# Start-up reordering: split norm-gain loading, staged x loads, and input-block transposes interleaved with the first projection steps

A Trainium2 kernel in raw Bass, reviewed for correctness before it was run.

## The reference

~~~python
import jax, jax.numpy as jnp
from jax import lax
import numpy as np
D_MODEL = 2048
BATCH = 1
SEQ = 256
DEPTH = 2
CHUNK = 64
N_HEADS = 16
HEAD_DIM = D_MODEL // N_HEADS
D_FF = -(-8 * D_MODEL // (3 * 256)) * 256
N_A = DEPTH // 2
N_B = DEPTH - N_A
Q_BLOCK = 128
EPS = 1e-6
kernel_name = "fox_yoco_stickbreaking_hybrid"
def rmsnorm(x, g):
    xf = x.astype(jnp.float32)
    y = xf * lax.rsqrt(jnp.mean(xf * xf, axis=-1, keepdims=True) + EPS) * g.astype(jnp.float32)
    return y.astype(x.dtype)
def split_heads(t):
    b, s, _ = t.shape
    return t.reshape(b, s, N_HEADS, HEAD_DIM).transpose(0, 2, 1, 3)
def merge_heads(o):
    b, h, s, d = o.shape
    return o.transpose(0, 2, 1, 3).reshape(b, s, h * d)
def to_blocks(t):
    b, h, s, d = t.shape
    return t.reshape(b, h, s // Q_BLOCK, Q_BLOCK, d).transpose(2, 0, 1, 3, 4)
def from_blocks(t):
    nb, b, h, q, d = t.shape
    return t.transpose(1, 2, 0, 3, 4).reshape(b, h, nb * q, d)
def forgetting_attention(q, k, v, log_f):
    b, h, s, _ = q.shape
    nb = s // Q_BLOCK
    c = jnp.cumsum(log_f, axis=-1)
    c_blocks = c.reshape(b, h, nb, Q_BLOCK).transpose(2, 0, 1, 3)
    key_pos = jnp.arange(s)
    scale = HEAD_DIM ** -0.5
    def block(args):
        q_blk, c_blk, i = args
        q_pos = i * Q_BLOCK + jnp.arange(Q_BLOCK)
        logits = jnp.einsum('bhqd,bhkd->bhqk', q_blk, k,
                            preferred_element_type=jnp.float32) * scale
        logits = logits + c_blk[..., :, None] - c[..., None, :]
        mask = key_pos[None, :] <= q_pos[:, None]
        logits = jnp.where(mask, logits, -jnp.inf)
        p = jax.nn.softmax(logits, axis=-1)
        return jnp.einsum('bhqk,bhkd->bhqd', p.astype(v.dtype), v)
    out = lax.map(block, (to_blocks(q), c_blocks, jnp.arange(nb)))
    return from_blocks(out)
def stick_breaking_attention(q, k, v):
    s = q.shape[2]
    nb = s // Q_BLOCK
    key_pos = jnp.arange(s)
    scale = HEAD_DIM ** -0.5
    def block(args):
        q_blk, i = args
        q_pos = i * Q_BLOCK + jnp.arange(Q_BLOCK)
        z = jnp.einsum('bhqd,bhkd->bhqk', q_blk, k,
                       preferred_element_type=jnp.float32) * scale
        mask = key_pos[None, :] < q_pos[:, None]
        log_beta = jax.nn.log_sigmoid(z)
        log_1m = jnp.where(mask, jax.nn.log_sigmoid(-z), 0.0)
        suffix = lax.cumsum(log_1m, axis=3, reverse=True) - log_1m
        weights = jnp.where(mask, jnp.exp(log_beta + suffix), 0.0)
        return jnp.einsum('bhqk,bhkd->bhqd', weights.astype(v.dtype), v)
    out = lax.map(block, (to_blocks(q), jnp.arange(nb)))
    return from_blocks(out)
def swiglu(x, w_gate, w_up, w_down):
    return (jax.nn.silu(x @ w_gate) * (x @ w_up)) @ w_down
def setup_inputs(seed: int = 0) -> dict:
    key = jax.random.key(seed)
    ks = jax.random.split(key, 16)
    d = D_MODEL
    f32 = jnp.float32
    nrm = lambda k, shape, fan_in: jax.random.normal(k, shape, f32) * (fan_in ** -0.5)
    return {
        "x": jax.random.normal(ks[0], (BATCH, SEQ, d), f32),
        "attn_norm": 1.0 + 0.02 * jax.random.normal(ks[1], (DEPTH, d), f32),
        "ffn_norm": 1.0 + 0.02 * jax.random.normal(ks[2], (DEPTH, d), f32),
        "a_w_in": nrm(ks[3], (N_A, d, 3 * d + N_HEADS), d),
        "a_b_f": 3.0 + 0.5 * jax.random.normal(ks[4], (N_A, N_HEADS), f32),
        "a_w_out": nrm(ks[5], (N_A, d, d), d),
        "kv_norm": 1.0 + 0.02 * jax.random.normal(ks[6], (d,), f32),
        "w_kv": nrm(ks[7], (d, 2 * d), d),
        "b_w_q": nrm(ks[8], (N_B, d, d), d),
        "b_w_out": nrm(ks[9], (N_B, d, d), d),
        "ffn_w_gate": nrm(ks[10], (DEPTH, d, D_FF), d),
        "ffn_w_up": nrm(ks[11], (DEPTH, d, D_FF), d),
        "ffn_w_down": nrm(ks[12], (DEPTH, D_FF, d), D_FF),
        "final_norm": 1.0 + 0.02 * jax.random.normal(ks[13], (d,), f32),
    }
def reference(x, attn_norm, ffn_norm, a_w_in, a_b_f, a_w_out, kv_norm, w_kv,
              b_w_q, b_w_out, ffn_w_gate, ffn_w_up, ffn_w_down, final_norm):
    d = D_MODEL
    h = x
    k_shared = None
    v_shared = None
    for layer in range(DEPTH):
        hn = rmsnorm(h, attn_norm[layer])
        if layer < N_A:
            proj = hn @ a_w_in[layer]
            q = split_heads(proj[..., :d])
            k = split_heads(proj[..., d:2 * d])
            v = split_heads(proj[..., 2 * d:3 * d])
            f_logit = proj[..., 3 * d:].astype(jnp.float32) + a_b_f[layer].astype(jnp.float32)
            log_f = jax.nn.log_sigmoid(f_logit).transpose(0, 2, 1)
            o = forgetting_attention(q, k, v, log_f)
            h = h + merge_heads(o) @ a_w_out[layer]
        else:
            j = layer - N_A
            q = split_heads(hn @ b_w_q[j])
            o = stick_breaking_attention(q, k_shared, v_shared)
            h = h + merge_heads(o) @ b_w_out[j]
        h = h + swiglu(rmsnorm(h, ffn_norm[layer]), ffn_w_gate[layer],
                       ffn_w_up[layer], ffn_w_down[layer])
        if layer == N_A - 1:
            kv = rmsnorm(h, kv_norm) @ w_kv
            k_shared = split_heads(kv[..., :d])
            v_shared = split_heads(kv[..., d:])
    return rmsnorm(h, final_norm)
_drawn_inputs = setup_inputs
def setup_inputs(seed=0):
    import zlib
    import numpy as np
    out = dict(_drawn_inputs(seed))
    spreads = {}
    factors = {'attn_norm': 4.209, 'ffn_norm': 2.878, 'kv_norm': 4.977, 'final_norm': 2.779}
    for name, (base, spread) in spreads.items():
        noise = np.random.default_rng([zlib.crc32(name.encode()), seed]).standard_normal(out[name].shape)
        drawn = base * np.exp(spread * noise) if base else spread * noise
        out[name] = __import__('jax').numpy.asarray(drawn.astype(out[name].dtype))
    for name, factor in factors.items():
        out[name] = (out[name] * factor).astype(out[name].dtype)
    return out
~~~

## The kernel before

This version passed the check below.

Parts that the change does not touch are left out, as marked.

~~~python
from contextlib import ExitStack
import concourse.bass as bass
from concourse import mybir
F32 = mybir.dt.float32
F32R = mybir.dt.float32r
BF16 = mybir.dt.bfloat16
ALU = mybir.AluOpType
ACT = mybir.ActivationFunctionType
AX_X = mybir.AxisListType.X
P = 128
COLS = 512
KT = 4
RAW = 4
SPLIT = 2
AHEAD = 2
HEADS_G = 4
MASKED = -1e30
EPS = 1e-6
def build(nc, x, attn_norm, ffn_norm, a_w_in, a_b_f, a_w_out, kv_norm, w_kv, b_w_q, b_w_out,
          ffn_w_gate, ffn_w_up, ffn_w_down, final_norm, out):
    _, S, D = x.shape
    NH = a_b_f.shape[1]
    DH = D // NH
    FF = ffn_w_gate.shape[2]
    T = S // P
    KD = D // P
    KF = FF // P
    SCALE = float(DH) ** -0.5
    assert (S, DH, COLS) == (2 * P, P, HEADS_G * DH) and D == 4 * COLS and attn_norm.shape[0] == 2
    NG = NH // HEADS_G
    KG = KD // KT
    NF = FF // COLS
    ND = D // COLS
    DOWN = [KT] * 2 + [3] * 4 + [KT] * 6
    assert sum(DOWN) == KF and len(DOWN) % RAW == 0 and KG % RAW == 0
    QKV_STEPS = 3 * KG
    STEPS = NG * QKV_STEPS + ND * KG + NF * 2 * KG + ND * len(DOWN)
    BLOCKS = 3 * NG + ND + 2 * NF + ND
# ... lines 39 to 41 left out
    OUT_ORDER = [(0, 0), (0, 1), (0, 2), (1, 0), (1, 1), (1, 2), (0, 3), (1, 3)] + \
                [(b, k) for b in range(2, ND) for k in range(KG)]
    TJ_OUT = [ND, 2 * ND + NF + ND + KG]
    TJ_FFN = [TJ_OUT[0] + ND, TJ_OUT[1] + ND]
    TJ_DOWN = TJ_FFN[0] + NF
    TJ_Q = TJ_DOWN + ND
    assert TJ_Q + KG == TJ_OUT[1]
    FIRST_STAGE = 2 * KG + 1
# ... lines 50 to 57 left out
    with ExitStack() as ctx:
        def sb(name, shape, dt, where=None):
            return (where or ctx).enter_context(nc.sbuf_tensor(name, shape, dt))
        def sem(name):
            return ctx.enter_context(nc.semaphore(name))
        res = sb("res", [P, T, D], F32)
        with ExitStack() as last:
            final_gain = sb("final_gain", [P, D], F32, last)
        xT = sb("xT", [P, KD, 2, S], F32R)
        raw = sb("raw", [P, RAW, KT, COLS], F32)
        w_hi = sb("w_hi", [P, SPLIT, KT, COLS], F32R)
        w_lo = sb("w_lo", [P, SPLIT, KT, COLS], F32R)
        mix = sb("mix", [P, T, COLS], F32)
        ident = sb("ident", [P, P], F32)
        ident_b = sb("ident_b", [P, P], BF16)
        mask_q = sb("mask_q", [P, P], BF16)
# ... lines 74 to 76 left out
        neg_ones = sb("neg_ones", [P, P], F32)
        gains = sb("gains", [P, 5, KD], F32)
        sums = sb("sums", [P, 5, T, ND], F32)
        ssq = sb("ssq", [P, 5, T], F32)
        meansq = sb("meansq", [P, 5, T], F32)
        neg_half = sb("neg_half", [P, T], F32)
        rstd = sb("rstd", [P, 5, T], F32)
        row_max = sb("row_max", [P, T], F32)
        neg_max = sb("neg_max", [P, T], F32)
        row_sum = sb("row_sum", [P, T], F32)
        row_inv = sb("row_inv", [P, T], F32)
        with ExitStack() as region:
            oT = sb("oT", [P, NH, 2, S], F32R, region)
            kn = sb("kn", [P, T, COLS], F32, region)
            vn = sb("vn", [P, T, COLS], F32, region)
            qkT = sb("qkT", [P, 2, S], F32, region)
            work0 = sb("work0", [P, 3 * P], F32, region)
            work1 = sb("work1", [P, 3 * P], F32, region)
            probsT = sb("probsT", [P, 3 * P], F32, region)
            with ExitStack() as fox:
                neg_c = sb("neg_c", [P, NH, S], F32, fox)
                gain_rows = sb("gain_rows", [5 * KD, P], F32, fox)
                f_raw = sb("f_raw", [P, KD, NH], F32, fox)
                f_w = sb("f_w", [P, KD, 2, NH], F32R, fox)
                f_bias = sb("f_bias", [P, NH], F32, fox)
                f_part = sb("f_part", [P, T, NH], F32, fox)
                f_logit = sb("f_logit", [P, T, NH], F32, fox)
                f_abs = sb("f_abs", [P, T, NH], F32, fox)
                f_exp = sb("f_exp", [P, T, NH], F32, fox)
                f_log1p = sb("f_log1p", [P, T, NH], F32, fox)
                log_f = sb("log_f", [P, T, NH], F32, fox)
                c_tok = sb("c_tok", [P, T, NH], F32, fox)
                c_row = sb("c_row", [NH, S], F32, fox)
            with ExitStack() as stick:
                xqT = sb("xqT", [P, KD, 2, S], F32R, stick)
        hid = sb("hid", [P, KF, 2, S], F32R)
        c_dram = nc.dram_tensor("c_rows", [NH, S], F32, kind="Internal").ap()
        acc = [[ctx.enter_context(nc.psum_tensor(f"acc{a}{t}", [P, COLS], F32)) for t in range(T)]
               for a in range(2)]
        tr = [ctx.enter_context(nc.psum_tensor(f"tr{a}", [P, COLS], F32)) for a in range(2)]
        ps_s = ctx.enter_context(nc.psum_tensor("ps_s", [P, COLS], F32))
        ps_o = ctx.enter_context(nc.psum_tensor("ps_o", [P, COLS], F32))
        ps_z = [ps_s, tr[1]]
        x_loaded = [sem(f"x_loaded{b}") for b in range(ND)]
        gains_loaded = sem("gains_loaded")
        f_loaded = sem("f_loaded")
        bias_loaded = sem("bias_loaded")
        ident_cleared = sem("ident_cleared")
        ident_ready = sem("ident_ready")
        consts_cleared = sem("consts_cleared")
        consts_ready = sem("consts_ready")
        gain_loaded = sem("gain_loaded")
        gained = sem("gained")
        gains_turned = sem("gains_turned")
        gains_ready = sem("gains_ready")
        raw_loaded = [sem(f"raw_loaded{i}") for i in range(RAW)]
        hi_ready = sem("hi_ready")
        lo_ready = sem("lo_ready")
        slab_done = sem("slab_done")
        acc0_ready = sem("acc0_ready")
# ... lines 137 to 174 left out
        out_t = out[0].rearrange("(t p) d -> p t d", p=P)
        win_t = tiles(a_w_in[0])
        wkv_t = tiles(w_kv)
        wq_t = tiles(b_w_q[0])
# ... lines 179 to 182 left out
        QKV_KINDS = ["qkv", "kqv"]
        def qkv_source(layer, kind):
            if layer == 0:
                return win_t, "qkv".index(kind) * D
            return (wq_t, 0) if kind == "q" else (wkv_t, "kv".index(kind) * D)
        ATTN, FFN, KV = (0, 1), (2, 3), 4
        def cols(i):
            return slice(i * COLS, (i + 1) * COLS)
        def of(i, n=COLS):
            return bass.ds(i * n, n)
        block = ctx.enter_context(nc.Block())
        @block.sync
        def _(sp):
            def load(s, slot, src, kts):
                if not (isinstance(s, int) and s < RAW):
                    sp.wait_ge(lo_ready, s - RAW + 1)
                sp.dma_start(raw[:, slot % RAW, 0:kts, :], src).then_inc(raw_loaded[slot % RAW], 16)
            for b in range(ND):
                sp.dma_start(res[:, :, cols(b)], x_t[:, :, cols(b)]).then_inc(x_loaded[b], 16)
            def qkv_group(layer, g):
                for step in range(QKV_STEPS):
                    src, at = qkv_source(layer, QKV_KINDS[layer][step // KG])
                    k0 = step % KG * KT
                    load(layer * STEPS + g * QKV_STEPS + step, step,
                         src[:, k0:k0 + KT, bass.ds(g * COLS + at, COLS)], KT)
            def ffn_block(layer, j):
                for step in range(2 * KG):
                    src = (gate_t, up_t)[step // KG][layer]
                    k0 = step % KG * KT
                    load(layer * STEPS + at_ffn + j * 2 * KG + step, step,
                         src[:, k0:k0 + KT, of(j)], KT)
            def down_block(layer, b):
                k0 = 0
                for step, kts in enumerate(DOWN):
                    load(layer * STEPS + at_down + b * len(DOWN) + step, step,
                         down_t[layer][:, k0:k0 + kts, of(b)], kts)
                    k0 += kts
            for layer in range(2):
# ... lines 221 to 228 left out
                if layer == 1:
                    sp.wait_ge(slab_done, STEPS + at_down)
                    sp.dma_start(final_gain[:, :], final_norm.partition_broadcast(P)).then_inc(gain_loaded, 16)
                with sp.Fori(1, ND) as b:
                    down_block(layer, b)
# ... lines 234 to 238 left out
        def _(pool):
            pool.memset(ident[:], 0.0).then_inc(ident_cleared, 1)
            pool.wait_ge(ident_cleared, 1)
            pool.affine_select(out=ident[:], in_=ident[:], compare_op=ALU.not_equal, fill=1.0, base=0,
                               pattern=[[-1, P]], channel_multiplier=1).then_inc(ident_ready, 1)
            pool.memset(ident_b[:], 0.0).then_inc(consts_cleared, 1)
# ... lines 245 to 275 left out
            pool.dma_start(neg_c[:, :, :].rearrange("p h s -> p (h s)"),
                           c_dram.rearrange("h s -> (h s)").partition_broadcast(P)).then_inc(neg_c_loaded, 16)
            for n in range(1, 5):
                norm(n)
        @block.scalar
        def _(act):
            def split_hi(s, slot, kts=KT):
                act.wait_ge(raw_loaded[slot % RAW], raw_uses(s, slot))
                if not (isinstance(s, int) and s < SPLIT):
                    act.wait_ge(slab_done, s - SPLIT + 1)
                act.activation(w_hi[:, slot % SPLIT, 0:kts, :], raw[:, slot % RAW, 0:kts, :], ACT.Copy)\
                    .then_inc(hi_ready, 1)
            def raw_uses(s, slot):
                return 16 // RAW * (s - slot % RAW) + 16
            def turn_hi(n, dst, k0, gain=None):
                for a in range(2):
                    act.wait_ge(turned, 2 * n + a + 1)
                    if gain is None:
                        last = act.activation(dst[:, bass.ds(k0 + 2 * a, 2), 0, :],
                                              tr[a][:, :].rearrange("p (k s) -> p k s", k=2), ACT.Copy)
                    else:
                        for i in range(2):
                            last = act.activation(dst[:, k0 + 2 * a + i, 0, :], tr[a][:, of(i, S)],
                                                  ACT.Copy, scale=gains[:, gain, bass.ds(k0 + 2 * a + i, 1)])
                    last.then_inc(turned_hi, 1)
            def squares(n, b):
                for t in range(T):
                    act.activation((ps_o, ps_s)[t][:, :], res[:, t, of(b)], ACT.Square,
                                   accum_out=sums[:, n, t, bass.ds(b, 1)]).then_inc(squares_ready, 1)
            def stage(layer, number, j, g):
                n = layer * NH + g * HEADS_G + j
                if number == 0:
                    act.wait_ge(qk_turned, n + 1)
                    act.activation(qkT[:, :, :].rearrange("p a s -> p (a s)"), tr[0][:, :], ACT.Copy)\
                        .then_inc(qk_copied, 1)
                elif number == 1 and layer == 0:
# ... lines 312 to 323 left out
                elif number == 2:
                    act.wait_ge(probs_turned, n + 1)
                    if layer == 0:
                        act.activation(probsT[:, :], tr[1][:, 0:3 * P], ACT.Copy).then_inc(probsT_ready, 1)
                    else:
                        act.activation(probsT[:, :], ps_z[j % 2][:, 0:3 * P], ACT.Exp).then_inc(probsT_ready, 1)
                elif number == 3:
                    act.wait_ge(head_summed, n + 1)
                    act.activation(oT[:, g * HEADS_G + j, 0, :], ps_o[:, 0:S], ACT.Copy).then_inc(head_hi, 1)
            def await_down(layer, b):
                act.wait_ge(acc_free, 2 * (layer * BLOCKS + BLOCKS - ND + b + 1))
                act.wait_ge(squares_ready, ((2 + 2 * layer) * ND + b) * T)
            def down_residual(layer, b):
                squares(2 + 2 * layer, b)
                if layer == 0:
                    for t in range(T):
                        copy = act.activation(mix[:, t, :], res[:, t, of(b)], ACT.Copy)
                    copy.then_inc(res_copied, 1)
            for at, g in ((ATTN[0], attn_norm), (FFN[0], ffn_norm), (KV, kv_norm.rearrange("(a d) -> a d", a=1))):
                act.dma_start(gain_rows[at * KD:(at + g.shape[0]) * KD, :], g.rearrange("a (k p) -> (a k) p", p=P))\
                    .then_inc(gains_loaded, 16)
            act.preload_act_table_set("natural_log_exp_and_others")
            act.wait_ge(gains_turned, 1)
            act.activation(gains[:, :, :].rearrange("p a k -> p (a k)"), tr[0][:, 0:5 * KD], ACT.Copy)\
                .then_inc(gains_ready, 1)
            act.wait_ge(gains_ready, 1)
            turn_hi(0, xT, 0, ATTN[0])
            act.dma_start(f_raw[:, :, :], win_t[:, :, 3 * D:3 * D + NH]).then_inc(f_loaded, 16)
            act.dma_start(f_bias[:, :], a_b_f[0].partition_broadcast(P)).then_inc(bias_loaded, 16)
            turn_hi(1, xT, KT, ATTN[0])
            turn_hi(2, xT, 2 * KT, ATTN[0])
            split_hi(0, 0)
            turn_hi(3, xT, 3 * KT, ATTN[0])
            split_hi(1, 1)
            act.wait_ge(f_loaded, 16)
            act.activation(f_w[:, :, 0, :], f_raw[:, :, :], ACT.Copy).then_inc(f_split_hi, 1)
            def qkv_group(layer, g, first):
                for step in range(QKV_STEPS):
                    s = layer * STEPS + g * QKV_STEPS + step
                    if first and layer == 1 and step == 0:
                        await_down(0, ND - 1)
                    split_hi(s + AHEAD, step + AHEAD)
                    if first and layer == 1 and step == 0:
                        down_residual(0, ND - 1)
                    if first and layer == 0 and step < 2:
                        for b in (2 * step, 2 * step + 1):
                            for t in range(T):
                                if b + t > 0:
                                    act.wait_ge(squares_ready, b * T + t)
                                act.activation(ps_o[:, :], res[:, t, cols(b)], ACT.Square,
                                               accum_out=sums[:, 0, t, b:b + 1]).then_inc(squares_ready, 1)
                    if first and layer == 1 and step == 1:
                        turn_hi(TJ_DOWN + ND - 1, xT, (ND - 1) * KT, KV)
                    if first and layer == 1 and 2 <= step < 2 + KG:
                        turn_hi(TJ_Q + step - 2, xqT, (step - 2) * KT, ATTN[1])
                    if first and layer == 0 and step == KG:
                        act.wait_ge(f_step, 2)
                        act.activation(f_abs[:, :, :], f_logit[:, :, :], ACT.Abs).then_inc(f_act, 1)
                        act.wait_ge(f_act, 1)
                        act.activation(f_exp[:, :, :], f_abs[:, :, :], ACT.Exp, scale=-1.0).then_inc(f_act, 1)
                        act.wait_ge(f_act, 2)
# ... lines 385 to 388 left out
            for layer in range(2):
# ... lines 390 to 394 left out
                for i, (b, k) in enumerate(OUT_ORDER):
                    s = layer * STEPS + at_out + i
                    split_hi(s + AHEAD, i + AHEAD)
                    for number, j, back in stages(i):
                        if back:
                            stage(layer, number, j, NG - 1)
                    if k == KG - 1:
                        act.wait_ge(acc_free, 2 * (layer * BLOCKS + 3 * NG + b + 1))
                        act.wait_ge(squares_ready, ((1 + 2 * layer) * ND + b) * T)
                        squares(1 + 2 * layer, b)
                    turn = OUT_TURNS.get(i)
                    if turn is not None:
                        turn_hi(TJ_OUT[layer] + turn, xT, turn * KT, FFN[layer])
                def ffn_block(j, first):
                    for step in range(2 * KG):
                        s = layer * STEPS + at_ffn + j * 2 * KG + step
                        blk = layer * BLOCKS + 3 * NG + ND + 2 * j
                        if step == KG - 1:
                            if first:
                                act.wait_ge(rstd_ready, 2 + 2 * layer)
                            for t in range(T):
# ... lines 416 to 419 left out
                                act.activation(mix[:, t, :], acc[(1 + layer) % 2][t][:, :], ACT.Sigmoid,
                                               scale=rstd[:, 1 + 2 * layer, t:t + 1]).then_inc(sig_ready, 1)
                        split_hi(s + AHEAD, step + AHEAD)
                        if step == 1:
                            if first:
                                turn_hi(TJ_OUT[layer] + ND - 1, xT, (ND - 1) * KT, FFN[layer])
                            else:
                                turn_hi(TJ_FFN[layer] + j - 1, hid, (j - 1) * KT)
                ffn_block(0, True)
                with act.Fori(1, NF) as j:
                    ffn_block(j, False)
                def down_block(b, first=False, last=False):
                    for step in range(len(DOWN)):
# ... lines 433 to 435 left out
                        if not (last and step + AHEAD >= len(DOWN)):
                            split_hi(s + AHEAD, step + AHEAD, DOWN[(step + AHEAD) % len(DOWN)])
                        if step == 1 and first:
                            turn_hi(TJ_FFN[layer] + NF - 1, hid, (NF - 1) * KT)
# ... lines 440 to 454 left out
        def _(dve):
            def split_lo(s, slot, kts=KT):
                dve.wait_ge(hi_ready, s + 1)
                dve.tensor_tensor(w_lo[:, slot % SPLIT, 0:kts, :], raw[:, slot % RAW, 0:kts, :],
                                  w_hi[:, slot % SPLIT, 0:kts, :].bitcast(F32), ALU.subtract)\
                    .then_inc(lo_ready, 1)
            def turn_lo(n, dst, k0, gain=None):
                for a in range(2):
                    dve.wait_ge(turned_hi, 2 * n + a + 1)
                    if gain is None:
                        last = dve.tensor_tensor(dst[:, bass.ds(k0 + 2 * a, 2), 1, :],
                                                 tr[a][:, :].rearrange("p (k s) -> p k s", k=2),
                                                 dst[:, bass.ds(k0 + 2 * a, 2), 0, :].bitcast(F32), ALU.subtract)
                    else:
                        for i in range(2):
                            k = k0 + 2 * a + i
                            last = dve.scalar_tensor_tensor(
                                out=dst[:, k, 1, :], in0=tr[a][:, of(i, S)], scalar=gains[:, gain, bass.ds(k, 1)],
                                in1=dst[:, k, 0, :].bitcast(F32), op0=ALU.mult, op1=ALU.subtract)
                    last.then_inc(turned_lo, 1)
# ... lines 475 to 514 left out
            def late(layer, number, j, g):
# ... lines 516 to 519 left out
                    dve.wait_ge(inv_ready, n + 1)
                    for t, (a, b) in enumerate(((0, P), (P, 3 * P))):
                        last = dve.tensor_scalar(work1[:, a:b], work1[:, a:b], row_inv[:, t:t + 1], None, ALU.mult)
                    last.then_inc(probs_ready, 1)
                elif number == 1:
                    dve.wait_ge(log_ready, n - NH + 1)
                    dve.scalar_tensor_tensor(out=work1[:, :], in0=ps_z[j % 2][:, 0:3 * P], scalar=0.0,
                                             in1=work0[:, :], op0=ALU.max, op1=ALU.add).then_inc(probs_ready, 1)
                elif number == 3:
                    dve.wait_ge(head_hi, n + 1)
                    dve.tensor_tensor(oT[:, g * HEADS_G + j, 1, :], ps_o[:, 0:S],
                                      oT[:, g * HEADS_G + j, 0, :].bitcast(F32), ALU.subtract)\
                        .then_inc(head_ready, 1)
            dve.wait_ge(gains_ready, 1)
            turn_lo(0, xT, 0, ATTN[0])
            turn_lo(1, xT, KT, ATTN[0])
            turn_lo(2, xT, 2 * KT, ATTN[0])
            split_lo(0, 0)
            turn_lo(3, xT, 3 * KT, ATTN[0])
            split_lo(1, 1)
            dve.wait_ge(f_split_hi, 1)
            dve.tensor_tensor(f_w[:, :, 1, :], f_raw[:, :, :], f_w[:, :, 0, :].bitcast(F32), ALU.subtract)\
                .then_inc(f_split_lo, 1)
            def qkv_group(layer, g, first):
                for step in range(QKV_STEPS):
                    s = layer * STEPS + g * QKV_STEPS + step
                    which = step // KG
                    if step % KG == KG - 1:
                        if first and step == KG - 1:
                            dve.wait_ge(rstd_ready, 1 + 2 * layer)
                        take_qkv(layer, QKV_KINDS[layer][which], layer * BLOCKS + 3 * g + which, s,
                                 acc[(which + layer) % 2])
                    if first and layer == 0 and step == KG:
                        dve.wait_ge(f_summed, 1)
                        dve.wait_ge(bias_loaded, 16)
                        for part, dst, add in ((0, f_part, None), (1, f_logit, f_part)):
                            if part == 1:
                                dve.wait_ge(f_step, 1)
                            for t in range(T):
                                at = (2 * t + part) * NH
                                mine = dve.scalar_tensor_tensor(
                                    out=dst[:, t, :], in0=ps_s[:, at:at + NH], scalar=rstd[:, 0, t:t + 1],
                                    in1=f_bias[:, :] if add is None else add[:, t, :],
                                    op0=ALU.mult, op1=ALU.add)
                            mine.then_inc(f_step, 1)
                    if first and layer == 0 and step == KG + 2:
                        dve.wait_ge(c_summed, 1)
                        dve.tensor_scalar(c_tok[:, :, :].rearrange("p t h -> p (t h)"), ps_s[:, 0:T * NH],
                                          -1.0, None, ALU.mult).then_inc(c_copied, 1)
                        dve.tensor_copy(c_row[:, :], ps_o[0:NH, 0:S]).then_inc(c_copied, 1)
                    if first and layer == 0 and step == FIRST_STAGE + 1:
                        dve.wait_ge(neg_c_loaded, 16)
                        dve.wait_ge(c_copied, 2)
                    todo = [(number, j, back) for number, j, back in stages(step) if not (first and back)]
                    for number, j, back in todo:
                        early(layer, number, j, g - back)
                    split_lo(s + AHEAD, step + AHEAD)
                    if first and layer == 1 and step == 1:
                        turn_lo(TJ_DOWN + ND - 1, xT, (ND - 1) * KT, KV)
                    if first and layer == 1 and 2 <= step < 2 + KG:
                        turn_lo(TJ_Q + step - 2, xqT, (step - 2) * KT, ATTN[1])
                    if first and layer == 0 and step == KG:
                        dve.wait_ge(f_act, 3)
                        dve.scalar_tensor_tensor(out=log_f[:, :, :], in0=f_logit[:, :, :], scalar=0.0,
                                                 in1=f_log1p[:, :, :], op0=ALU.min, op1=ALU.subtract)\
                            .then_inc(f_step, 1)
                    for number, j, back in todo:
                        late(layer, number, j, g - back)
            for layer in range(2):
                qkv_group(layer, 0, True)
                with dve.Fori(1, NG) as g:
                    qkv_group(layer, g, False)
                for i, (b, k) in enumerate(OUT_ORDER):
# ... lines 593 to 596 left out
                    for number, j in todo:
                        early(layer, number, j, NG - 1)
                    split_lo(s + AHEAD, i + AHEAD)
                    for number, j in todo:
                        late(layer, number, j, NG - 1)
                    turn = OUT_TURNS.get(i)
                    if turn is not None:
                        turn_lo(TJ_OUT[layer] + turn, xT, turn * KT, FFN[layer])
                def ffn_block(j, first):
                    for step in range(2 * KG):
# ... lines 607 to 617 left out
                        if step == 2 * KG - 1:
                            dve.wait_ge(acc_free, 2 * (blk + 1))
                            for t in range(T):
                                tile_summed(t, blk + 1, s)
                                dve.scalar_tensor_tensor(
                                    out=mix[:, t, :], in0=acc[layer % 2][t][:, :],
                                    scalar=rstd[:, 1 + 2 * layer, t:t + 1], in1=mix[:, t, :],
                                    op0=ALU.mult, op1=ALU.mult).then_inc(acc_free, 1)
                        split_lo(s + AHEAD, step + AHEAD)
                        if step == 1:
                            if first:
                                turn_lo(TJ_OUT[layer] + ND - 1, xT, (ND - 1) * KT, FFN[layer])
                            else:
                                turn_lo(TJ_FFN[layer] + j - 1, hid, (j - 1) * KT)
                ffn_block(0, True)
                with dve.Fori(1, NF) as j:
                    ffn_block(j, False)
                def down_block(b, first=False, last=False):
                    for step in range(len(DOWN)):
# ... lines 637 to 640 left out
                        if not (last and step + AHEAD >= len(DOWN)):
                            split_lo(s + AHEAD, step + AHEAD, DOWN[(step + AHEAD) % len(DOWN)])
                        if step == 1 and first:
                            turn_lo(TJ_FFN[layer] + NF - 1, hid, (NF - 1) * KT)
                        elif step == 1 and layer == 0:
                            turn_lo(TJ_DOWN + b - 1, xT, (b - 1) * KT, KV)
# ... lines 647 to 664 left out
        def _(pe):
            def slab(s, slot, kts, stat, k0, bank, first, last, blk, back=2, gates=None):
# ... lines 667 to 687 left out
                if gates == KG - 1:
                    gate.then_inc(f_summed, 1)
            def turn(n, src, b):
                for a in range(2):
                    if n_past_first(n):
                        pe.wait_ge(turned_lo, 2 * n + a - 1)
                    for i in range(2):
                        for t in range(T):
                            mm = pe.transpose(tr[a][:, i * S + t * P:i * S + (t + 1) * P],
                                              src(t, b, 2 * a + i), ident[:, :])
                    mm.then_inc(turned, 1)
            def n_past_first(n):
                return not (isinstance(n, int) and n == 0)
            def from_res(t, b, i):
                return res[:, t, b * COLS + i * P:b * COLS + (i + 1) * P]
            def from_mix(t, b, i):
                return mix[:, t, i * P:(i + 1) * P]
            def stage(layer, number, j, g):
                n = layer * NH + g * HEADS_G + j
                head = slice(j * DH, (j + 1) * DH)
                if number == 0:
                    if j == 0:
                        pe.wait_ge(acc_free, 2 * (layer * BLOCKS + 3 * g + 2))
                    for a, src in enumerate((mix, kn)):
                        for t in range(T):
                            mm = pe.transpose(tr[0][:, a * S + t * P:a * S + (t + 1) * P],
                                              src[:, t, head], ident[:, :])
                    mm.then_inc(qk_turned, 1)
                elif number == 1 and layer == 0:
# ... lines 717 to 734 left out
                elif number == 2 and layer == 0:
                    pe.wait_ge(probs_ready, n + 1)
                    for i in range(3):
                        mm = pe.transpose(tr[1][:, i * P:(i + 1) * P], work1[:, i * P:(i + 1) * P], ident[:, :])
                    mm.then_inc(probs_turned, 1)
                elif number == 2:
# ... lines 741 to 744 left out
                    pe.matmul(z[:, P:S], neg_ones[:, :], work1[:, S:S + P], start=False, stop=False,
                              skip_group_check=True)
                    mm = pe.matmul(z[:, S:S + P], neg_suffix[:, :], work1[:, S:S + P], start=False, stop=True,
                                   skip_group_check=True)
                    mm.then_inc(probs_turned, 1)
                else:
                    if j == 0:
                        pe.wait_ge(acc_free, 2 * (layer * BLOCKS + 3 * g + 3))
                    if not (isinstance(n, int) and n == 0):
                        pe.wait_ge(head_ready, n)
                    pe.wait_ge(probsT_ready, n + 1)
                    pe.matmul(ps_o[:, 0:S], vn[:, 0, head], probsT[:, 0:S], start=True, stop=False)
                    mm = pe.matmul(ps_o[:, P:S], vn[:, 1, head], probsT[:, S:S + P], start=False, stop=True)
                    mm.then_inc(head_summed, 1)
            pe.wait_ge(ident_ready, 1)
            pe.wait_ge(gains_loaded, 16 * 3)
            pe.transpose(tr[0][:, 0:5 * KD], gain_rows[:, :], ident[0:5 * KD, 0:5 * KD]).then_inc(gains_turned, 1)
            pe.wait_ge(gains_ready, 1)
            for b in range(ND):
                pe.wait_ge(x_loaded[b], 16)
                turn(b, from_res, b)
            def qkv_group(layer, g, first):
                for step in range(QKV_STEPS):
                    s = layer * STEPS + g * QKV_STEPS + step
                    which, k = divmod(step, KG)
                    kind = QKV_KINDS[layer][which]
                    stat = xqT if layer == 1 and kind == "q" else xT
                    if first and which == 0:
                        pe.wait_ge(turned_lo, 2 * ((TJ_DOWN if layer else 0) + k + 1))
                    if first and stat is xqT:
                        pe.wait_ge(turned_lo, 2 * (TJ_Q + k + 1))
                    slab(s, step, KT, stat, k * KT, acc[(which + layer) % 2], k == 0, k == KG - 1,
                         layer * BLOCKS + 3 * g + which, 1 if which == 0 and not first else 2,
                         step - 1 if first and layer == 0 and 1 <= step <= KG else None)
                    if first and layer == 0 and step == 0:
                        pe.wait_ge(f_split_lo, 1)
                    if first and layer == 1 and step == 1:
                        pe.wait_ge(acc_free, 2 * BLOCKS)
                        turn(TJ_DOWN + ND - 1, from_res, ND - 1)
                    if first and layer == 1 and 2 <= step < 2 + KG:
                        turn(TJ_Q + step - 2, from_res, step - 2)
                    if first and layer == 0 and step == KG + 2:
                        pe.wait_ge(consts_ready, 5)
                        pe.wait_ge(f_step, 3)
                        pe.matmul(ps_s[:, 0:NH], neg_prefix[:, :], log_f[:, 0, :], start=True, stop=True)
                        pe.matmul(ps_s[:, NH:2 * NH], neg_ones[:, :], log_f[:, 0, :], start=True, stop=False)
                        pe.matmul(ps_s[:, NH:2 * NH], neg_prefix[:, :], log_f[:, 1, :], start=False, stop=True)
                        pe.matmul(ps_o[0:NH, 0:P], log_f[:, 0, :], neg_prefix[:, :], start=True, stop=True)
                        pe.matmul(ps_o[0:NH, P:S], log_f[:, 0, :], neg_ones[:, :], start=True, stop=False)
                        mm = pe.matmul(ps_o[0:NH, P:S], log_f[:, 1, :], neg_prefix[:, :], start=False, stop=True)
                        mm.then_inc(c_summed, 1)
                    if first and layer == 0 and step == FIRST_STAGE:
# ... lines 797 to 800 left out
            for layer in range(2):
# ... lines 802 to 804 left out
                for i, (b, k) in enumerate(OUT_ORDER):
# ... lines 806 to 812 left out
                    if t is not None:
                        pe.wait_ge(acc_free, 2 * (layer * BLOCKS + 3 * NG + t + 1))
                        turn(TJ_OUT[layer] + t, from_res, t)
                def ffn_block(j, first):
                    for step in range(2 * KG):
                        which, k = divmod(step, KG)
                        blk = layer * BLOCKS + 3 * NG + ND + 2 * j
                        if first and which == 0:
                            pe.wait_ge(turned_lo, 2 * (TJ_OUT[layer] + k + 1))
                        slab(layer * STEPS + at_ffn + j * 2 * KG + step, step, KT, xT, k * KT,
                             acc[(1 + which + layer) % 2], k == 0, k == KG - 1, blk + which)
                        if step == 1:
                            pe.wait_ge(acc_free, 2 * blk)
                            if first:
                                turn(TJ_OUT[layer] + ND - 1, from_res, ND - 1)
                            else:
                                turn(TJ_FFN[layer] + j - 1, from_mix, 0)
                ffn_block(0, True)
                with pe.Fori(1, NF) as j:
                    ffn_block(j, False)
                def down_block(b, first=False):
                    k0 = 0
                    blk = layer * BLOCKS + BLOCKS - ND + b
                    for step, kts in enumerate(DOWN):
# ... lines 837 to 842 left out
                        if step == 1 and first:
                            pe.wait_ge(acc_free, 2 * blk)
                            turn(TJ_FFN[layer] + NF - 1, from_mix, 0)
                        elif step == 1 and layer == 0:
                            pe.wait_ge(res_copied, b)
# ... lines 848 to 851 left out
OUT_TURNS = {8: 0, 9: 1, 13: 2}
_INS = ["x", "attn_norm", "ffn_norm", "a_w_in", "a_b_f", "a_w_out", "kv_norm", "w_kv", "b_w_q", "b_w_out",
        "ffn_w_gate", "ffn_w_up", "ffn_w_down", "final_norm"]
def kernel(**inputs):
# ... lines 856 to 861 left out
    for name in _INS:
        a = _np.ascontiguousarray(inputs[name])
        arrays[f"in_{name}_dram"] = a
        args.append(nc.dram_tensor(f"in_{name}_dram", a.shape, _mybir.dt.from_np(a.dtype), kind="ExternalInput").ap())
    shape = inputs["x"].shape
    args.append(nc.dram_tensor("out_0_dram", shape, _mybir.dt.float32, kind="ExternalOutput").ap())
# ... lines 868 to 871 left out
~~~

## The change

The change shortens the time before the first projection matmul. The attention gains and, of x, only the first two column blocks are fetched and turned up front; blocks 2 and 3 are loaded between weight slabs and turned behind slabs 0 and 1. The FFN and KV gains go through a second transpose into `ps_o`, off the critical path. The forget-gate loads are issued earlier, and the layer-0 squares move one step later.

~~~diff
--- before.py
+++ after.py
@@ -94,9 +94,10 @@
             work1 = sb("work1", [P, 3 * P], F32, region)
             probsT = sb("probsT", [P, 3 * P], F32, region)
             with ExitStack() as fox:
                 neg_c = sb("neg_c", [P, NH, S], F32, fox)
-                gain_rows = sb("gain_rows", [5 * KD, P], F32, fox)
+                attn_rows = sb("attn_rows", [2 * KD, P], F32, fox)
+                gain_rows = sb("gain_rows", [3 * KD, P], F32, fox)
                 f_raw = sb("f_raw", [P, KD, NH], F32, fox)
                 f_w = sb("f_w", [P, KD, 2, NH], F32R, fox)
                 f_bias = sb("f_bias", [P, NH], F32, fox)
                 f_part = sb("f_part", [P, T, NH], F32, fox)
@@ -117,8 +118,9 @@
         ps_s = ctx.enter_context(nc.psum_tensor("ps_s", [P, COLS], F32))
         ps_o = ctx.enter_context(nc.psum_tensor("ps_o", [P, COLS], F32))
         ps_z = [ps_s, tr[1]]
         x_loaded = [sem(f"x_loaded{b}") for b in range(ND)]
+        attn_loaded = sem("attn_loaded")
         gains_loaded = sem("gains_loaded")
         f_loaded = sem("f_loaded")
         bias_loaded = sem("bias_loaded")
         ident_cleared = sem("ident_cleared")
@@ -196,12 +198,16 @@
             def load(s, slot, src, kts):
                 if not (isinstance(s, int) and s < RAW):
                     sp.wait_ge(lo_ready, s - RAW + 1)
                 sp.dma_start(raw[:, slot % RAW, 0:kts, :], src).then_inc(raw_loaded[slot % RAW], 16)
-            for b in range(ND):
+            def load_x(b):
                 sp.dma_start(res[:, :, cols(b)], x_t[:, :, cols(b)]).then_inc(x_loaded[b], 16)
+            load_x(0)
+            load_x(1)
             def qkv_group(layer, g):
                 for step in range(QKV_STEPS):
+                    if isinstance(g, int) and layer == 0 and step in (1, 2):
+                        load_x(step + 1)
                     src, at = qkv_source(layer, QKV_KINDS[layer][step // KG])
                     k0 = step % KG * KT
                     load(layer * STEPS + g * QKV_STEPS + step, step,
                          src[:, k0:k0 + KT, bass.ds(g * COLS + at, COLS)], KT)
@@ -338,26 +344,27 @@
                 if layer == 0:
                     for t in range(T):
                         copy = act.activation(mix[:, t, :], res[:, t, of(b)], ACT.Copy)
                     copy.then_inc(res_copied, 1)
-            for at, g in ((ATTN[0], attn_norm), (FFN[0], ffn_norm), (KV, kv_norm.rearrange("(a d) -> a d", a=1))):
-                act.dma_start(gain_rows[at * KD:(at + g.shape[0]) * KD, :], g.rearrange("a (k p) -> (a k) p", p=P))\
-                    .then_inc(gains_loaded, 16)
+            act.dma_start(attn_rows[:, :], attn_norm.rearrange("a (k p) -> (a k) p", p=P)).then_inc(attn_loaded, 16)
             act.preload_act_table_set("natural_log_exp_and_others")
+            act.dma_start(gain_rows[0:2 * KD, :], ffn_norm.rearrange("a (k p) -> (a k) p", p=P)).then_inc(gains_loaded, 16)
+            act.dma_start(gain_rows[2 * KD:3 * KD, :], kv_norm.rearrange("(k p) -> k p", p=P)).then_inc(gains_loaded, 16)
+            act.dma_start(f_raw[:, :, :], win_t[:, :, 3 * D:3 * D + NH]).then_inc(f_loaded, 16)
+            act.dma_start(f_bias[:, :], a_b_f[0].partition_broadcast(P)).then_inc(bias_loaded, 16)
             act.wait_ge(gains_turned, 1)
-            act.activation(gains[:, :, :].rearrange("p a k -> p (a k)"), tr[0][:, 0:5 * KD], ACT.Copy)\
+            act.activation(gains[:, 0:2, :].rearrange("p a k -> p (a k)"), tr[0][:, 0:2 * KD], ACT.Copy)\
                 .then_inc(gains_ready, 1)
             act.wait_ge(gains_ready, 1)
             turn_hi(0, xT, 0, ATTN[0])
-            act.dma_start(f_raw[:, :, :], win_t[:, :, 3 * D:3 * D + NH]).then_inc(f_loaded, 16)
-            act.dma_start(f_bias[:, :], a_b_f[0].partition_broadcast(P)).then_inc(bias_loaded, 16)
+            split_hi(0, 0)
             turn_hi(1, xT, KT, ATTN[0])
-            turn_hi(2, xT, 2 * KT, ATTN[0])
-            split_hi(0, 0)
-            turn_hi(3, xT, 3 * KT, ATTN[0])
             split_hi(1, 1)
             act.wait_ge(f_loaded, 16)
             act.activation(f_w[:, :, 0, :], f_raw[:, :, :], ACT.Copy).then_inc(f_split_hi, 1)
+            act.wait_ge(gains_turned, 2)
+            act.activation(gains[:, 2:5, :].rearrange("p a k -> p (a k)"), ps_o[:, 0:3 * KD], ACT.Copy)\
+                .then_inc(gains_ready, 1)
             def qkv_group(layer, g, first):
                 for step in range(QKV_STEPS):
                     s = layer * STEPS + g * QKV_STEPS + step
                     if first and layer == 1 and step == 0:
@@ -365,9 +372,11 @@
                     split_hi(s + AHEAD, step + AHEAD)
                     if first and layer == 1 and step == 0:
                         down_residual(0, ND - 1)
                     if first and layer == 0 and step < 2:
-                        for b in (2 * step, 2 * step + 1):
+                        turn_hi(2 + step, xT, (2 + step) * KT, ATTN[0])
+                    if first and layer == 0 and 1 <= step <= 2:
+                        for b in (2 * step - 2, 2 * step - 1):
                             for t in range(T):
                                 if b + t > 0:
                                     act.wait_ge(squares_ready, b * T + t)
                                 act.activation(ps_o[:, :], res[:, t, cols(b)], ACT.Square,
@@ -531,12 +540,10 @@
                                       oT[:, g * HEADS_G + j, 0, :].bitcast(F32), ALU.subtract)\
                         .then_inc(head_ready, 1)
             dve.wait_ge(gains_ready, 1)
             turn_lo(0, xT, 0, ATTN[0])
+            split_lo(0, 0)
             turn_lo(1, xT, KT, ATTN[0])
-            turn_lo(2, xT, 2 * KT, ATTN[0])
-            split_lo(0, 0)
-            turn_lo(3, xT, 3 * KT, ATTN[0])
             split_lo(1, 1)
             dve.wait_ge(f_split_hi, 1)
             dve.tensor_tensor(f_w[:, :, 1, :], f_raw[:, :, :], f_w[:, :, 0, :].bitcast(F32), ALU.subtract)\
                 .then_inc(f_split_lo, 1)
@@ -573,8 +580,10 @@
                     todo = [(number, j, back) for number, j, back in stages(step) if not (first and back)]
                     for number, j, back in todo:
                         early(layer, number, j, g - back)
                     split_lo(s + AHEAD, step + AHEAD)
+                    if first and layer == 0 and step < 2:
+                        turn_lo(2 + step, xT, (2 + step) * KT, ATTN[0])
                     if first and layer == 1 and step == 1:
                         turn_lo(TJ_DOWN + ND - 1, xT, (ND - 1) * KT, KV)
                     if first and layer == 1 and 2 <= step < 2 + KG:
                         turn_lo(TJ_Q + step - 2, xqT, (step - 2) * KT, ATTN[1])
@@ -756,14 +765,16 @@
                     pe.matmul(ps_o[:, 0:S], vn[:, 0, head], probsT[:, 0:S], start=True, stop=False)
                     mm = pe.matmul(ps_o[:, P:S], vn[:, 1, head], probsT[:, S:S + P], start=False, stop=True)
                     mm.then_inc(head_summed, 1)
             pe.wait_ge(ident_ready, 1)
-            pe.wait_ge(gains_loaded, 16 * 3)
-            pe.transpose(tr[0][:, 0:5 * KD], gain_rows[:, :], ident[0:5 * KD, 0:5 * KD]).then_inc(gains_turned, 1)
+            pe.wait_ge(attn_loaded, 16)
+            pe.transpose(tr[0][:, 0:2 * KD], attn_rows[:, :], ident[0:2 * KD, 0:2 * KD]).then_inc(gains_turned, 1)
             pe.wait_ge(gains_ready, 1)
-            for b in range(ND):
+            for b in range(2):
                 pe.wait_ge(x_loaded[b], 16)
                 turn(b, from_res, b)
+            pe.wait_ge(gains_loaded, 16 * 2)
+            pe.transpose(ps_o[:, 0:3 * KD], gain_rows[:, :], ident[0:3 * KD, 0:3 * KD]).then_inc(gains_turned, 1)
             def qkv_group(layer, g, first):
                 for step in range(QKV_STEPS):
                     s = layer * STEPS + g * QKV_STEPS + step
                     which, k = divmod(step, KG)
@@ -775,8 +786,11 @@
                         pe.wait_ge(turned_lo, 2 * (TJ_Q + k + 1))
                     slab(s, step, KT, stat, k * KT, acc[(which + layer) % 2], k == 0, k == KG - 1,
                          layer * BLOCKS + 3 * g + which, 1 if which == 0 and not first else 2,
                          step - 1 if first and layer == 0 and 1 <= step <= KG else None)
+                    if first and layer == 0 and step < 2:
+                        pe.wait_ge(x_loaded[2 + step], 16)
+                        turn(2 + step, from_res, 2 + step)
                     if first and layer == 0 and step == 0:
                         pe.wait_ge(f_split_lo, 1)
                     if first and layer == 1 and step == 1:
                         pe.wait_ge(acc_free, 2 * BLOCKS)
~~~

## The check

The check is the build for the chip, then a run in the instruction-level simulator with its race detector on. The run must end, and the outputs must be finite and agree with the reference within bounds. The ways it can end:

A. it passes
B. a data race: two accesses to the same memory (SBUF, PSUM or DRAM) that nothing orders, a PSUM bank conflict among them
C. a semaphore race: a wait that different increments can meet, or an increment or clear that is not ordered with a wait and can change what the wait sees
D. deadlock or hang: instructions wait on each other for ever, whether the build finds the cycle, the simulator stops, or the run times out
E. NaN or inf turns up in an output or on the way
F. wrong values: finite, but they differ from the reference by more than the check allows
G. a read of memory that was never written or still holds another tile's data, or an access out of bounds
H. the build refuses the kernel: no space, an operand or instruction that the hardware rules do not allow, or a check of the builder such as low-precision accumulation
I. the chip stops the program with an error

## The review, before the run

Numbers used: T=2, KD=16, KT=KG=ND=4, RAW=4, SPLIT=AHEAD=2.

**Deadlock around the interleaved turns.** SP issues x0, x1, slab 0, x2, slab 1, x3, slab 2 and slab 3. None of these waits, because `load` waits only from s=4.
- PE does turn(0), turn(1), the second gain transpose, slab 0, turn(2), the `f_split_lo` wait, slab 1, turn(3), slab 2.
- ACT does turn_hi(0), split_hi(0), turn_hi(1), split_hi(1), f_w, the gain copy, split_hi(2), turn_hi(2), split_hi(3), turn_hi(3). DVE follows the same order.
- split_hi(2) needs `slab_done` 1. Slab 0 needs `turned_lo` 2 and the slab-0 split, and precedes turn(2) on PE.
- turn(2) needs `turned_lo` 3 and 4, both from turn_lo(1).
- split_hi(3) needs slab 1, which needs `turned_lo` 4 and the second split.
- turn(3) needs `turned_lo` 5 and 6, from turn_lo(2).
- Slab 2 needs 6 and slab 3 needs 8. Step 2's split_hi(4) needs `slab_done` 3.
- DVE's step-3 `rstd_ready` wait needs eight squares. ACT finishes them in step 2, before any of its own work that needs DVE step 3. No cycle is found.

**`isinstance(g, int)` in SP.** If group 0 were a `Fori` trip, x2 and x3 would never load. The existing `isinstance(s, int) and s < RAW` guard, and the peeled group 0 on DVE, indicate a Python-integer first call. The `layer == 0` test prevents a repeat.

**`ps_o`.** This place deserves the least trust.
- PE writes the gain transpose; ACT reads it after `act.wait_ge(gains_turned, 2)`.
- ACT's first Square then overwrites `ps_o` with no wait of its own, since b+t=0.
- A chain closes this: gain copy, then turn_hi(2) raising `turned_hi` to 5, then turn_lo(2) raising `turned_lo` to 5. PE's turn(3) waits for that value and raises `turned` to 7, and turn_hi(3) waits for 7 before the squares at step 1.
- PE's next write to `ps_o` is the cumsum at step 6. It waits for `f_step` 3, which follows `rstd_ready` and so all eight squares.

**`gains`.**
- Nobody waits for `gains_ready` 2. Columns 2 to 4 are first used in the FFN turns.
- DVE reads them after a `turned_hi` increment that ACT makes after the copy.
- ACT's own later read waits on `turned` through the same ACT, DVE and PE loop. The existing `last.then_inc` idiom already relies on in-order completion within an engine.
- The early reads of gains[0] touch other bytes than the second write. Attention layer 1 is in the first copy.

**`tr[0]`, `tr[1]`.** The attention-gain transpose is consumed before PE passes `gains_ready` 1. Each later start-up turn waits `2 * n + a - 1`, which covers DVE's last read of that bank and ACT's read before it. Stage 0 first reuses `tr[0]` after `acc_free`, behind turn_lo(3) in DVE order.

**`res`.** ACT never waits on `x_loaded`. PE does, and `turned` carries that order. turn_hi(3) in step 1 precedes the squares of blocks 2 and 3 in step 2. The square waits `b * T + t` still run 1 to 7.

**`xT`.** Slab 0 reads k 0–3 while other slices are written. Each slab waits for its own `turned_lo` count. The gate matmul trails by one step.

**Semaphores.** `attn_loaded` has one DMA and waits for 16. `gains_loaded` has two DMAs and waits for 32, their full sum. `gains_turned` and `gains_ready` each have one in-order producer.

**Shapes.** attn_rows is [32,128] and transposes to 32 columns, matching gains[:, 0:2]. gain_rows is [48,128], with FFN in rows 0–31 and KV in 32–47, matching gains[:, 2:5]. The identity slices are 32 and 48 wide.

**Space.** The extra 512 bytes per partition lie in the fox region, about 69 KiB with the shared part. `hid` at 88 KiB sets the peak there. xqT reuses the gain rows only in layer 1, long after PE read them.

**Numerics.** The arithmetic is unchanged. The moved `f_raw` and `f_bias` loads have fresh destinations and their own semaphores.

Chances: A 91%, B 4%, C 1%, D 2%, E 0.5%, F 0.5%, G 0.5%, H 0.4%, I 0.1%.

Forecast: A.

## The result

The version passed the check.

## Which parts matter

Each of these was run through the same check:

- the change without its part at lines 342 to 356 (from `for at, g in ((ATTN[0], attn_norm), (FFN[0], ffn_norm), (KV, kv_norm.r`) of the kernel before: was refused by the build ("IndexError: slice (Some(32), Some(64), None) for dimension 0 is out of range [0, 48] for [48, 128] /   line 884, in kernel: build(nc, *args) /   line 286, in build: @block.scalar")
- the change without its part at lines 360 to 369 (from `def qkv_group(layer, g, first):`) of the kernel before: deadlocked ("DeadlockException: Deadlock detected! / simulate(): machine quiescent with 32 timeline(s) still parked — deadlock: /   core 0 I-2338: parked on SemWait { wait: SyncWait { sync_type: semaphore, id: 127, ant_name: Some("turned_hi"), wait_mode: sem_ge_imm, wait_value: Some(5), wait_reg: None }, receive_overhead_ns: 7 }")
- the change without its part at lines 760 to 779 (from `pe.wait_ge(gains_loaded, 16 * 3)`) of the kernel before: was refused by the build ("AssertionError: matmul contraction dimension (K) mismatch: lhsT has 48, rhs has 80 /   line 877, in kernel: build(nc, *args) /   line 673, in build: @block.tensor")

## Why

The start-up is a three-engine hand-off, and the change moves every side of it together.

**Turns 2 and 3.**
- ACT, DVE and PE each leave start-up after turn 1. At that point `turned`, `turned_hi` and `turned_lo` can each reach 4.
- In step 0, PE runs slab 0 and then `turn(2 + step, from_res, 2 + step)`. ACT runs `split_hi(2)` and then `turn_hi(2)`. DVE runs `split_lo(2)` and then `turn_lo(2)`. Step 1 does the same for turn 3.
- By the line `pe.wait_ge(turned_lo, 2 * n + a - 1)`, turn 2 needs counts 3 and 4, which turn 1 has given. Turn 3 needs 5 and 6, which turn 2 gives.

The deadlocked run shows how tight this is. It lacked the ACT part at `def qkv_group(layer, g, first):` and parked on `turned_hi` at 5. By its line range that part also holds the second gain copy and the move of the squares, but no printed wait asks for the copy's `gains_ready` 2.
- In the printed code that is `turn_lo(2)` in DVE's step 0, which precedes any increment of `turned_lo` to 5.
- PE, after slab 1, waits at turn 3 for that 5, so slab 2 is never issued.
- ACT reaches `split_hi(4)` in step 2 and waits for `slab_done` 3. Its next printed `turn_hi` lies behind that, in the output-projection loop.
- So DVE waits for ACT, ACT for PE, and PE for DVE. The message shown names only the `turned_hi` wait; the other two are reckoned from the code.

**The split gain rows.** The other two partial runs were refused by the build.
- The old DMA loop asks for rows 32 to 64 of a 48-row tensor.
- The old transpose pairs 48 rows with an 80-wide identity.
- So the load, the transpose and the tensor shape have to change together. The new code uses 32 rows into `gains[:, 0:2, :]` and 48 rows into `gains[:, 2:5, :]`.

**`ps_o`.**
- PE's second gain transpose is read by ACT after `act.wait_ge(gains_turned, 2)`.
- The first Square, now in step 1, overwrites `ps_o` without a direct wait. Before it, `turn_hi(3)` waits for `turned` 7. PE gives that only after `turned_lo` 5, which follows `turned_hi` 5 from `turn_hi(2)`. ACT issues `turn_hi(2)` after the gain copy.
- PE next writes `ps_o` in step 6, after `pe.wait_ge(f_step, 3)`. `f_step` 3 follows the squares through `rstd_ready`; the lines that compute it are partly left out.

**`res` blocks 2 and 3.** ACT never waits on `x_loaded`; the order comes through PE's wait and `turned`.

**`gains_loaded`.** Two DMAs share it, and PE waits for `16 * 2`. The Trainium skill's "DMA: Bandwidth & Descriptors" page says a semaphore shared by DMAs in flight can reach a partial count before the first has landed. Waiting for the full sum avoids that. A wait for 16 would not (not run).

**What is not settled.** The full version passed with the race detector on, so no race was found in `ps_o`, `gains` or `res`. No run removed one of those orderings alone, so the chains above are read from code. No run shows whether start-up is shorter.

## On a chip

A simulator pass leaves open whether the start-up is faster on a chip; nothing shown measures it. The Trainium skill's "VectorE: DVE Perf Modes" page reports stale per-partition operands when a ScalarE accumulator output feeds the next operation's `scale` with no semaphore between. By the code, both gain copies here have a semaphore wait before their `scale` use, the second one through the turn counts.

## The review in hindsight

The forecast was right. The deciding step was the count under "Deadlock around the interleaved turns", which gave turn 2 its `turned_lo` 3 and 4 and turn 3 its 5 and 6. The run without ACT's part stops at `turned_hi` 5, inside that same chain. The review also closed the `ps_o` overwrite through `turned` 7 instead of resting on ACT's program order alone.

One sentence is thin: "The `layer == 0` test prevents a repeat." That test only excludes layer 1. Groups 1 to 3 of layer 0 are excluded by `isinstance(g, int)`, provided those groups run under a `Fori` on SP. The pass supports the peeled first call, since PE's wait on `x_loaded[2 + step]` would otherwise never be met.

## What to carry to other kernels

When a hand-off between engines is moved into a later loop step, place the moved call on every engine and recount each wait in each engine's own code order. Here, leaving out ACT's share deadlocked at the first `turned_hi` count that share would have given. When a staging tensor is split, change its loads, its transpose and its shape together. A wait on a semaphore shared by several DMAs in flight should ask for their full sum.
